# A change to a kernel

A Trainium2 kernel in Tile. Each change is traced through the code before it is run; then its result is given, and at the end why.

## The inputs

From the reference program:

~~~python
D_MODEL = 1024
BATCH = 1
SEQ = 512
DEPTH = 2
HEAD_DIM = 64
N_SLOTS = D_MODEL // HEAD_DIM
SB_HEADS = N_SLOTS // 2
SB_WIDTH = SB_HEADS * HEAD_DIM
DIFF_HEADS = N_SLOTS // 4
DIFF_VDIM = 2 * HEAD_DIM
DIFF_WIDTH = DIFF_HEADS * DIFF_VDIM
DIFF_QK_WIDTH = DIFF_HEADS * 2 * HEAD_DIM
EVEN_IN = 3 * SB_WIDTH + 2 * DIFF_QK_WIDTH + DIFF_WIDTH
DIL_HEADS = N_SLOTS
ODD_IN = 3 * DIL_HEADS * HEAD_DIM
DIL_BRANCHES = ((128, 1), (512, 4), (2048, 16))
W_MAX = 2048
Q_BLOCK = 128
NUM_BUCKETS = 32
MAX_DISTANCE = 128
D_FF = 4 * D_MODEL
PLE_DIM = 256
N_EVEN = (DEPTH + 1) // 2
N_ODD = DEPTH // 2
NORM_EPS = 1e-6
SUBLN_EPS = 1e-5
NEG = -1e30
kernel_name = "hybrid_stickbreak_diff_dilated_trunk"
_drawn_inputs = setup_inputs
def setup_inputs(seed: int = 0) -> dict:
    key = jax.random.key(seed)
    ks = jax.random.split(key, 24)
    nrm = jax.random.normal
    f32 = jnp.float32
    D = D_MODEL
    return {
        "x": nrm(ks[0], (BATCH, SEQ, D), f32),
        "p": nrm(ks[1], (DEPTH, BATCH, SEQ, PLE_DIM), f32),
        "t5_table": 0.5 * nrm(ks[2], (NUM_BUCKETS, N_SLOTS), f32),
        "w_in_even": nrm(ks[3], (N_EVEN, D, EVEN_IN), f32) * D ** -0.5,
        "w_out_even": nrm(ks[4], (N_EVEN, SB_WIDTH + DIFF_WIDTH, D), f32) * (SB_WIDTH + DIFF_WIDTH) ** -0.5,
        "lambda_q1": 0.1 * nrm(ks[5], (N_EVEN, HEAD_DIM), f32),
        "lambda_k1": 0.1 * nrm(ks[6], (N_EVEN, HEAD_DIM), f32),
        "lambda_q2": 0.1 * nrm(ks[7], (N_EVEN, HEAD_DIM), f32),
        "lambda_k2": 0.1 * nrm(ks[8], (N_EVEN, HEAD_DIM), f32),
        "subln_g": 1.0 + 0.02 * nrm(ks[9], (N_EVEN, DIFF_VDIM), f32),
        "w_in_odd": nrm(ks[10], (N_ODD, D, ODD_IN), f32) * D ** -0.5,
        "w_out_odd": nrm(ks[11], (N_ODD, DIL_HEADS * HEAD_DIM, D), f32) * (DIL_HEADS * HEAD_DIM) ** -0.5,
        "norm_mix_g": 1.0 + 0.02 * nrm(ks[12], (DEPTH, D), f32),
        "norm_mlp_g": 1.0 + 0.02 * nrm(ks[13], (DEPTH, D), f32),
        "w_mlp_up": nrm(ks[14], (DEPTH, D, D_FF), f32) * D ** -0.5,
        "w_mlp_down": nrm(ks[15], (DEPTH, D_FF, D), f32) * D_FF ** -0.5,
        "norm_ple_g": 1.0 + 0.02 * nrm(ks[16], (DEPTH, D), f32),
        "w_ple_gate": nrm(ks[17], (DEPTH, D, D), f32) * D ** -0.5,
        "w_ple_proj": nrm(ks[18], (DEPTH, PLE_DIM, D), f32) * PLE_DIM ** -0.5,
        "final_norm_g": 1.0 + 0.02 * nrm(ks[19], (D,), f32),
    }
def setup_inputs(seed=0):
    import zlib
    import numpy as np
    out = dict(_drawn_inputs(seed))
    spreads = {}
    factors = {'lambda_q1': 8.0,
     'lambda_k2': 2.956,
     'subln_g': 5.209,
     'norm_mix_g': 2.82,
     'norm_mlp_g': 2.744,
     'norm_ple_g': 8.0,
     'final_norm_g': 2.841}
    for name, (base, spread) in spreads.items():
        noise = np.random.default_rng([zlib.crc32(name.encode()), seed]).standard_normal(out[name].shape)
        drawn = base * np.exp(spread * noise) if base else spread * noise
        out[name] = __import__('jax').numpy.asarray(drawn.astype(out[name].dtype))
    for name, factor in factors.items():
        out[name] = (out[name] * factor).astype(out[name].dtype)
    return out
~~~

## The kernel

This version passes the check below. Parts that the changes do not touch are left out, as marked.

~~~python
import math
from contextlib import ExitStack
from itertools import chain
import numpy as np
import concourse.bass as bass
import concourse.tile as tile
from concourse import mybir
from concourse.masks import make_identity
from concourse._compat import with_exitstack
F32 = mybir.dt.float32
F32R = mybir.dt.float32r
I32 = mybir.dt.int32
AF = mybir.ActivationFunctionType
ALU = mybir.AluOpType
AX = mybir.AxisListType
P = 128
D = 1024
S = 512
KT = D // P
QT = S // P
HD = 64
FF = 4 * D
PLE = 256
DEPTH = 2
NORM_EPS = 1e-6
SUBLN_EPS = 1e-5
LAMBDA_INIT = 0.8 - 0.6 * math.exp(-0.3 * 0)
BIG = 1e30
UL = 640
LOAD = (3, 1)
SHIFT = 96
COMBINE = ((0,), (1,), (2, 3), ())
WARM = 10
PVLAG = 2
GROUPS = ((2, 3, 0, 1), (0, 1, 2, 3))
SEVEN = {(1, 0), (1, 1), (1, 2), (2, 0), (2, 1), (2, 2), (3, 0), (3, 1)}
def _bucket(dist):
    n = np.maximum(dist, 0)
    nf = np.maximum(n, 1).astype(np.float32)
    large = 16 + (np.log(nf / np.float32(16)) / np.float32(math.log(8.0)) * np.float32(16)).astype(np.int32)
    return np.where(n < 16, n, np.minimum(large, 31))
# ... lines 42 to 61 left out
):
    nc = tc.nc
    uid = [0]
    def nm(s):
        uid[0] += 1
        return f"{s}_{uid[0]}"
    cpool = ctx.enter_context(tc.tile_pool(name="cpool", bufs=1))
    dpool = ctx.enter_context(tc.tile_pool(name="dpool", bufs=1, space=bass.MemoryType.DRAM))
    wpool = ctx.enter_context(tc.tile_pool(name="wpool", bufs=2))
    apool = ctx.enter_context(tc.tile_pool(name="apool", bufs=8))
    spool = ctx.enter_context(tc.tile_pool(name="spool", bufs=8))
    psum = ctx.enter_context(tc.tile_pool(name="psum", bufs=2, space=bass.MemoryType.PSUM))
    def const(shape, name, dtype=F32):
        return cpool.tile(shape, dtype, tag=name, name=name)
    T_BUFS = {"rs0": 1, "rs1": 1, "e": 5, "tmp": 1, "tmp2": 3}
    mix = []
    def t2k(tag, pool=None, dtype=F32):
        return (pool or (mix[0] if tag in ("tmp", "tmp2") else spool)).tile([P, S], dtype, tag=tag, name=nm(tag), bufs=T_BUFS.get(tag, 2))
    def col(name="c"):
        return mix[1].tile([P, 6], F32, tag="col", name=nm(name), bufs=10)
    PS_BUFS = {"mm": 2, "sc": 2, "tp": 2, "pv": 2}
    def ps(tag):
        return psum.tile([P, S], F32, tag=tag, name=nm(tag), bufs=PS_BUFS[tag])
    wide = ["mm", "mm", "sc", "sc", "tp", "tp", "pv", "pv"]
    wide_i = [0]
    def ps_wide():
        t = ps(wide[wide_i[0] % 8])
        wide_i[0] += 1
        return t
    lo_eng = [nc.gpsimd]
    def wload(src):
        raw = wpool.tile([P, src.shape[-1]], F32, tag="raw", name=nm("raw"), bufs=2)
        load[:] = [nc.sync.dma_start(raw, src).ins]
        return raw
    load = []
    def wsplit(raw, i, nk, n, pool=None):
        bufs = 4
        hi = (pool or wpool).tile([P, nk, n], F32R, tag="wh", name=nm("wh"), bufs=bufs)
        lo = (pool or wpool).tile([P, nk, n], F32R, tag="wl", name=nm("wl"), bufs=bufs)
# ... lines 101 to 111 left out
    def block(src, nk, n):
        raw = wload(src)
        return [wsplit(raw, i, nk, n) for i in range(src.shape[-1] // (nk * n))]
    warm_end = []
    def mm3(acc, lh, ll, rh, rl, start, stop, again=False):
        mm = nc.tensor.matmul(acc, lh, rh, start=start, stop=False, skip_group_check=again)
        if warm_end:
            order(mm.ins, warm_end.pop())
        nc.tensor.matmul(acc, lh, rl, start=False, stop=False, skip_group_check=again)
        return mm.ins, nc.tensor.matmul(acc, ll, rh, start=False, stop=stop, skip_group_check=again).ins
    def lin(acc, wh, wl, ahl, k0, nk, start=True, stop=True):
        for k in range(nk):
            ah, al = ahl[k0 + k]
            mm3(acc, wh[:, k], wl[:, k], ah, al, start and k == 0, stop and k == nk - 1)
    def lin_units(accs, ws, ahl, k0, nk, outer):
        pairs = [(i, k) for k in range(nk) for i in range(len(accs))] if outer else \
            [(i, k) for i in range(len(accs)) for k in range(nk)]
        for i, k in pairs:
            ah, al = ahl[k0 + k]
            mm3(accs[i], ws[i][0][:, k], ws[i][1][:, k], ah, al, k == 0, k == nk - 1)
            yield 2.0
    def run(units):
        for _ in units:
            pass
    LEAD = 8.0
    def interleave(units, total, steps):
        spent, at = -LEAD, 0
        for cost in units:
            spent += cost
            while at < len(steps) and at * (total - LEAD) < spent * len(steps):
                steps[at]()
                at += 1
        for step in steps[at:]:
            step()
    last_split, last_lo = [], []
    def split_tile(src, scale=None, bufs=8, behind=()):
        hi = apool.tile([P, S], F32R, tag="hi", name=nm("hi"), bufs=bufs)
        lo = apool.tile([P, S], F32R, tag="lo", name=nm("lo"), bufs=bufs)
        if scale is None:
            a = nc.scalar.activation(hi, src, AF.Copy)
            b = nc.vector.tensor_tensor(lo, src, hi.bitcast(F32), op=ALU.subtract)
            for later, earlier in zip((a, b), behind):
                order(later.ins, earlier)
        else:
            last_split[:] = [nc.scalar.activation(hi, src, AF.Copy, scale=scale).ins]
            last_lo[:] = [nc.vector.scalar_tensor_tensor(lo, src, scale, hi.bitcast(F32), op0=ALU.mult, op1=ALU.subtract).ins]
        return hi, lo
# ... lines 159 to 168 left out
    nc.vector.memset(eps_s, SUBLN_EPS)
    def rsqrt(y, t, mean, eps, eps_t, scale=1.0, tables=None):
        ln = nc.scalar.activation(y, mean, AF.Ln, bias=eps_t, scale=scale)
        if tables is not None:
            order(ln.ins, tables)
        ex = nc.scalar.activation(y, y, AF.Exp, scale=-0.5)
        nc.vector.tensor_tensor(t, y, y, op=ALU.mult)
        nc.vector.scalar_tensor_tensor(t, mean, eps / scale, t, op0=ALU.add, op1=ALU.mult)
        root[:] = [ex.ins, nc.vector.scalar_tensor_tensor(y, t, 3.0 / scale, y, op0=ALU.subtract, op1=ALU.mult).ins]
    root = []
    def use_tables(after):
        ins = nc.scalar.preload_act_table_set("natural_log_exp_and_others").ins
        for a in after:
            order(ins, a)
        return ins
    def order(later, earlier):
        tc.add_manual_dep(
            later, earlier.name,
            mybir.DependencyInfo(mybir.DependencyClass.NoSync, mybir.DependencyReason.DATA),
            reason="activation tables")
    late_add, gate = [], []
    class Norm:
        def __init__(self, kind, layer):
            self.kind, self.layer, self.hl, self.acc, self.adds = kind, layer, {}, None, []
        def done(self, k, stats=True, dma=None, defer=None):
            self.hl[k] = split_tile(h[k], gcol(self.kind, self.layer, k))
            if stats:
                self.stats(k, dma=dma, defer=defer)
        def stats(self, k, after=(), dma=None, defer=None):
            sq = dma if dma is not None and self.acc is not None else t2k("e" if self.acc else f"rs{(self.kind + self.layer) % 2}")
            act = nc.scalar.activation(sq, h[k], AF.Square)
# ... lines 200 to 210 left out
            else:
                add = nc.vector.tensor_tensor(self.acc, self.acc, sq, op=ALU.add)
                self.adds.append(add.ins)
                for a in late_add:
                    order(add.ins, a)
        def finish(self, tables=None, tag="tp"):
            mp = ps(tag)
            hi, lo = t2k("e", dtype=F32R), t2k("e", dtype=F32R)
            nc.scalar.activation(hi, self.acc, AF.Copy)
            nc.vector.tensor_tensor(lo, self.acc, hi.bitcast(F32), op=ALU.subtract)
            nc.tensor.matmul(mp, ones_r, hi, start=True, stop=False)
            nc.tensor.matmul(mp, ones_r, lo, start=False, stop=True)
            rsqrt(self.acc, t2k("e"), mp, NORM_EPS, eps_n, tables=tables)
            return self.acc
        def parts(self):
            return [self.hl[k] for k in range(KT)]
    def newton(y, x, t):
        nc.vector.tensor_tensor(t, y, y, op=ALU.mult)
        nc.vector.scalar_tensor_tensor(t, t, -0.5, x, op0=ALU.mult, op1=ALU.mult)
        nc.vector.scalar_tensor_tensor(y, t, 1.5, y, op0=ALU.add, op1=ALU.mult)
    def rsqrt_cols(dst, x, t):
        nc.vector.tensor_scalar(dst.bitcast(I32), x.bitcast(I32), 1, None, op0=ALU.arith_shift_right)
        nc.vector.tensor_scalar(
            dst.bitcast(I32), dst.bitcast(I32), -1, 0x5F3759DF, op0=ALU.mult, op1=ALU.add)
        for _ in range(3):
            newton(dst, x, t)
    def tok_cols(rstd):
        rp = ps("tp")
        for t in range(QT):
            nc.tensor.transpose(rp[:, t * P:(t + 1) * P], rstd[:, t * P:(t + 1) * P], ident)
        rc = mix[1].tile([P, QT], F32, tag="rcol", name=nm("rcol"), bufs=2)
        nc.vector.tensor_scalar(rc, rp.rearrange("p (t c) -> p t c", c=P)[:, :, 0], -0.5, None, op0=ALU.mult)
        return rc
    hall = const([P, KT, S], "h")
    h = [hall[:, k] for k in range(KT)]
    def gcol(kind, layer, k):
        j = 16 * kind + 8 * layer + k
        return gcols[:, j:j + 1]
# ... lines 249 to 253 left out
    for _ in range(WARM):
        warm_end[:] = [nc.tensor.matmul(warm[:, 0:P], ident, ident, start=True, stop=True).ins]
    norm = Norm(0, 0)
    raw0 = wpool.tile([P, 2 * KT * P], F32, tag="raw", name=nm("raw"), bufs=2)
    raw0v = raw0.rearrange("p (i k c) -> p i k c", i=2, k=KT)
    src0 = w_in[0, 0].rearrange("p (i k c) -> p i k c", i=2, k=KT)
    blk0 = [tuple(wpool.tile([P, KT, P], F32R, tag=t, name=nm(t), bufs=4) for t in ("wh", "wl")) for _ in range(2)]
# ... lines 261 to 266 left out
    for k in range(KT):
        norm.done(k, stats=False)
        if k in chunks:
            for i, (hi, lo) in enumerate(blk0):
                ck = chunks[k]
                nc.scalar.activation(hi[:, ck], raw0v[:, i, ck], AF.Copy)
                nc.vector.tensor_tensor(lo[:, ck], raw0v[:, i, ck], hi[:, ck].bitcast(F32), op=ALU.subtract)
    urow = dpool.tile([2, 16, UL], F32, tag="urow", name="urow")
    def prepare():
        a, b, c, d = (mix[0].tile([P, S], F32, tag="bias", name=nm("prep"), bufs=4) for _ in range(4))
# ... lines 277 to 286 left out
        for c0, src, offm in ((0, a[0:32], (b[0:16], c[0:16])),
                              (512, d[0:32, 0:128], (d[0:16, 128:256], d[0:16, 256:384]))):
            up = ps("pv" if c0 == 0 else "tp")[0:16, 0:src.shape[-1]]
            nc.tensor.matmul(up, d[0:32, 384:400], src, start=True, stop=True)
            for l in range(2):
                nc.vector.scalar_tensor_tensor(offm[l], up, -1.0, offm[l], op0=ALU.mult, op1=ALU.add)
# ... lines 293 to 296 left out
        nc.vector.tensor_tensor(neglam, lsum[:, 1:2], lsum[:, 0:1], op=ALU.subtract)
        nc.vector.tensor_scalar(neglam, neglam, -LAMBDA_INIT, None, op0=ALU.add)
        nc.vector.tensor_scalar(gsub, gcols[:, 48:49], -0.5 * (D // P) * (1.0 - LAMBDA_INIT), None, op0=ALU.mult)
    pjd = dpool.tile([DEPTH, KT, P, S], F32, tag="pjd", name="pjd")
    def ple_units(layer):
        raw = wpool.tile([P, 2 * KT * P], F32, tag="raw", name=nm("raw"), bufs=2)
        nc.sync.dma_start(raw[:, 0:2 * S].rearrange("p (k c) -> p k c", k=2), pT[layer].rearrange("k p c -> p k c"))
        ph, pl = wsplit(raw, 0, 2, S)
        raw = wload(w_proj[layer])
        for c in range(2):
            wh, wl = wsplit(raw, c, 2, 512)
            for i in range(4):
# ... lines 309 to 316 left out
                t = mix[0].tile([P, S], F32, tag="bias", name=nm("pjt"), bufs=4) if i % 2 else t2k("tmp2")
                nc.scalar.activation(t, acc, AF.Copy)
                nc.sync.dma_start(pjd[layer, 4 * c + i], t)
                while late_copies and i == 3:
                    late_copies.pop()()
    late_copies = []
    KLB = 2
    kl_i = [0]
    def mixer(layer, norm, nxt):
        st = ExitStack()
        mpool = st.enter_context(tc.tile_pool(name=f"mpool{layer}", bufs=2))
        small = st.enter_context(tc.tile_pool(name=f"small{layer}", bufs=2))
        mix[:] = [mpool, small]
        klz = [[mpool.tile([P, S], F32R, tag=f"klz{s}{x}", name=nm("klz"), bufs=1) for x in range(KLB)]
# ... lines 331 to 334 left out
        NSLOT = 13
        pth = [mpool.tile([P, NSLOT, P], F32R, tag=f"pth{i}", name=nm("pth"), bufs=1) for i in range(2)]
        ptl = [mpool.tile([P, NSLOT, P], F32R, tag=f"ptl{i}", name=nm("ptl"), bufs=1) for i in range(2)]
# ... lines 338 to 340 left out
        keep = [] if layer else [small.tile([P, S + 8], F32, tag=f"keep{x}", name=nm("keep"), bufs=1) for x in range(2)]
        keep_i = [0]
        if keep:
            diag = mpool.tile([P, S], F32, tag="diag", name=nm("diag"), bufs=1)
# ... lines 345 to 350 left out
        def statistics():
            if not layer:
                for k in range(KT):
                    norm.stats(k, last_split)
            stat["rstd"] = norm.finish(use_tables(sig_tail) if layer else None)
        nblk = [0]
        def next_block():
            nblk[0] += 1
            return w_in[layer, nblk[0] - 1]
        first = []
        lead_in = ["sc", "sc", "mm", "mm", "pv", "tp"]
        oT = [mpool.tile([P, S], F32, tag=f"o{k}", name=nm("o"), bufs=1) for k in range(KT)]
        def project(g, cur):
            kind = "dil" if layer else ("sb" if g < 2 else "diff")
            start = not first
            first.append(g)
            v = mpool.tile([P, QT, 512], F32R, tag="v", name=nm("v"), bufs=2)
            def values():
                raw = wload(next_block())
                banks = [ps(lead_in.pop(0)) if start else ps("mm") for _ in range(QT // 2)]
                accs = [b[:, c:c + 256] for b in banks for c in (0, 256)]
                for half in range(2):
                    wh, wl = wsplit(raw, half, 4, 256)
                    if half and "rcol" not in stat:
                        stat["rcol"] = tok_cols(stat["rstd"])
                    for t in range(QT):
# ... lines 377 to 384 left out
            def evacuate_values(t0, accs):
                made = []
                for t, acc in enumerate(accs, t0):
# ... lines 388 to 390 left out
                    else:
                        src = acc.rearrange("p (a c) -> p a c", a=4)
                        vv = v[:, t, :].rearrange("p (a b c) -> p a b c", a=4, b=2)
                        vh, vl = vv[:, :, 0, :], vv[:, :, 1, :]
                    nc.scalar.activation(vh, src, AF.Copy, scale=sc)
                    made.append((vl, src, sc, vh))
                for vl, src, sc, vh in made:
                    nc.vector.scalar_tensor_tensor(vl, src, sc, vh.bitcast(F32), op0=ALU.mult, op1=ALU.subtract)
            heads = []
            def queries_keys():
                qscale = -0.5 * HD ** -0.5 if kind == "sb" else 0.5 * HD ** -0.5
                qk, waiting = [], []
                for isq in (True, False):
                    src = next_block()
                    lo_eng[0] = nc.vector if start else nc.gpsimd
# ... lines 406 to 408 left out
                    if start and isq:
                        yield from lin_units(accs, blk, ahl, 0, KT, True)
                        waiting = accs
                        continue
                    if start and not layer:
                        prepare()
                    for i, acc in enumerate(accs):
                        yield from lin_units([acc], [blk[i]], ahl, 0, KT, False)
                        if waiting:
                            statistics()
                            for x, held in enumerate(waiting):
                                evacuate(True, x, held, qk, qscale)
                            waiting = []
                        evacuate(isq, i, acc, qk, qscale)
            def evacuate(isq, i, acc, qk, qscale):
                rstd = stat["rstd"]
                late = not isq and i and layer == 0 and g in groups[2:]
                f = t2k("tmp") if late else acc
                nc.vector.scalar_tensor_tensor(f, acc, qscale if isq else -0.5, rstd, op0=ALU.mult, op1=ALU.mult)
                ends = [(slice(0, 64), slice(64, 128)), (slice(64, 128), slice(0, 64))]
                if isq:
                    qq = [mpool.tile([P, S], F32R, tag="qq", name=nm("qq"), bufs=5) for _ in ends]
                    for q, (a, b) in zip(qq, ends):
                        nc.scalar.activation(q[a], f[a], AF.Copy)
                    for q, (a, b) in zip(qq, ends):
                        nc.vector.tensor_tensor(q[b], f[a], q[a].bitcast(F32), op=ALU.subtract)
# ... lines 435 to 437 left out
                khs = [mpool.tile([P, S], F32R, tag="kh", name=nm("kh"), bufs=5) for _ in ends]
                kl_i[0] += 1
                def copies(which):
                    for s in which:
                        a, b = ends[s]
                        nc.scalar.activation(khs[s][a], f[a], AF.Copy)
                        nc.scalar.activation(khs[s][b], f[a], AF.Copy)
                    for s in which:
                        a = ends[s][0]
                        nc.vector.tensor_tensor(kls[s][a], f[a], khs[s][a].bitcast(F32), op=ALU.subtract)
# ... lines 448 to 461 left out
        def scores(hd, i):
            q, kh, kl = hd
            n = max(256, P * (i + 1))
            sp = ps("sc")
            qs = slice(i * P, (i + 1) * P)
            nc.tensor.matmul(sp[:, 0:n], q[:, qs], kh[:, 0:n], start=True, stop=False)
            nc.tensor.matmul(sp[:, 0:n], q[:, qs], kl[:, 0:n], start=False, stop=True)
            return sp
        def load_bias(slot):
            bt = mpool.tile([P, S], F32, tag="bias", name=nm("bias"), bufs=4)
            src = bass.AP(tensor=urow.tensor, offset=urow.offset + (layer * 16 + slot) * UL + 1, ap=[[1, P], [1, S]])
            nc.sync.dma_start(bt, src)
            return bt
        def soft(hd, bt, i, mn, s):
            n = P * (i + 1)
            sp = scores(hd, i)
            e = t2k("e")
            nc.vector.tensor_tensor_reduce(
                e[:, 0:n], sp[:, 0:n], bt[:, 0:n][:, ::-1], op0=ALU.add, op1=ALU.min,
                scale=1.0, scalar=3e38, accum_out=mn)
            nc.scalar.activation(e[:, 0:n], e[:, 0:n], AF.Exp, scale=-1.0, bias=mn, accum_out=s)
            return e
        def transpose(e, i):
            tp = ps("tp")
            for j in range(i + 1):
                nc.tensor.transpose(tp[:, j * P:(j + 1) * P], e[:, j * P:(j + 1) * P], ident)
            return tp
        def transposed(tp, i, pt):
            n = P * (i + 1)
            src = tp[:, 0:n].rearrange("p (j c) -> p j c", c=P)
            dh = pth[pt][:, i:i + 3 * i + 1:3, :]
            dl = ptl[pt][:, i:i + 3 * i + 1:3, :]
            a = nc.scalar.activation(dh, src, AF.Copy)
            evicts[:] = [a.ins, nc.vector.tensor_tensor(dl, src, dh.bitcast(F32), op=ALU.subtract).ins]
        evicts = []
        def pv(parts):
            op = ps("pv")
            nmm = len(parts) * QT
            c = 0
            for j in range(QT):
                s0, q0 = (11, 256) if j == 3 else (4 * j, P * j)
                for stat, pt in parts:
                    mov = pt[:, s0:3 * j + 4, :].rearrange("p a b -> p (a b)")
                    nc.tensor.matmul(op[:, q0:S], stat(j), mov, start=c == 0, stop=c == nmm - 1)
                    c += 1
            return op
        def attend(g, kind, v, heads):
            LAG = 3
# ... lines 510 to 513 left out
            def weights(x, i, evict):
# ... lines 515 to 529 left out
                if kind == "dil":
# ... lines 531 to 536 left out
                    nc.vector.reciprocal(r, s)
                    nc.scalar.activation(e[:, 0:n], e[:, 0:n], AF.Copy, scale=r)
                    return e
                evict()
# ... lines 541 to 545 left out
                nc.scalar.activation(e[:, 0:n], sp[:, 0:n], AF.Sigmoid)
                sg = nc.scalar.activation(kn, sp[:, 0:n], AF.Sigmoid, scale=-1.0)
                sig_tail[:] = [sg.ins]
                kr = kn[:, ::-1]
# ... lines 550 to 552 left out
            def combine(x):
                hi, lo = pth[pts[x]], ptl[pts[x]]
                if kind == "diff":
# ... lines 556 to 558 left out
                    o = oT[2 * g + x]
                    nc.scalar.activation(o, op, AF.Copy)
                    hi, rs, lo = t2k("tmp2", dtype=F32R), t2k("tmp2"), t2k("tmp2", dtype=F32R)
                    nc.scalar.activation(rs, op, AF.Square)
                    nc.scalar.activation(hi, rs, AF.Copy)
                    nc.vector.tensor_tensor(lo, rs, hi.bitcast(F32), op=ALU.subtract)
                    squares[x] = hi, rs, lo
# ... lines 566 to 570 left out
                o = oT[2 * g + x // 2]
                nc.scalar.activation(o[a], op[b], AF.Copy)
                nc.vector.tensor_tensor(o[a], op[a], o[a], op=ALU.add)
            def subnorm(x):
                o = oT[2 * g + x]
                hi, rs, lo = squares.pop(x)
                mp = ps("pv")
                nc.tensor.matmul(mp, ones_r, hi, start=True, stop=False)
                nc.tensor.matmul(mp, ones_r, lo, start=False, stop=True)
                rsqrt(rs, t2k("tmp2"), mp, SUBLN_EPS, eps_s, scale=float(D // P))
                nc.vector.scalar_tensor_tensor(o, o, gsub, rs, op0=ALU.mult, op1=ALU.mult)
            def step(n):
                m = n - LAG
                evict = lambda: None
                if 0 <= m < QT * nh:
                    tp = transpose(ready.pop(m), m % QT)
# ... lines 587 to 599 left out
        tiles = [2 * g + d for g in groups for d in range(2)]
        ohl = []
        def spread(units, every):
            for x, cost in enumerate(units):
                if x % every == 0 and len(ohl) < 6:
                    ohl.append(split_tile(oT[tiles[len(ohl)]]))
                yield cost
        def out_first(behind=()):
            for c in range(4):
                blk = block(w_outa[layer, c], 6, P)
                accs = [ps("mm") for _ in range(2)]
                for k, i in [(k, i) for k in range(6) for i in range(2)] if c == 0 else \
                        [(k, i) for i in range(2) for k in range(6)]:
                    if k == len(ohl):
                        ohl.append(split_tile(oT[tiles[k]], behind=behind if k else ()))
                    mm3(accs[i], blk[i][0][:, k], blk[i][1][:, k], *ohl[k], k == 0, k == 5)
                    yield 2.0
                    if k == 5:
                        nc.vector.tensor_tensor(h[2 * c + i], h[2 * c + i], accs[i], op=ALU.add)
# ... lines 619 to 640 left out
    HW = S // 2
    T1, B11, T3, B21, B22, T2, T4 = range(7)
    A22, A11, A21, A12 = range(4)
    part_d = dpool.tile([DEPTH, QT, P, D], F32, tag="part", name="part")
    def mlp(layer, fpool, norm, nxt):
        ahl = norm.parts()
        rstd, hidden, combos, nat, low, high = [], {}, [], [], [], []
        NCH = 4
        def quarter(dtype=F32):
            return fpool.tile([P, 2, S], dtype, tag="q", name=nm("q"), bufs=3)
        def differences(u):
            nc.vector.tensor_tensor(u[:, 0], u[:, 0], u[:, 1], op=ALU.subtract)
            nc.vector.tensor_tensor(u[:, 1], u[:, 3], u[:, 1], op=ALU.subtract)
            nc.vector.scalar_tensor_tensor(u[:, 3], u[:, 0], -1.0, u[:, 3], op0=ALU.mult, op1=ALU.subtract)
            nc.vector.scalar_tensor_tensor(u[:, 2], u[:, 3], -1.0, u[:, 2], op0=ALU.mult, op1=ALU.subtract)
        def combine_inputs(m):
            u = quarter().rearrange("p a c -> p (a c)").rearrange("p (a c) -> p a c", a=4)
            for j in range(2):
                k = 2 * m + j
                nc.scalar.activation(
                    u[:, 2 * j:2 * j + 2].rearrange("p a c -> p (a c)"), h[k], AF.Copy, scale=gcol(1, layer, k))
            differences(u)
            hi, lo = (fpool.tile([P, SHIFT * (not m and t == "th") + 4 * HW], F32R, tag=f"{t}{m}", name=nm(t), bufs=1)[:, -4 * HW:]
                      .rearrange("p (a c) -> p a c", a=4) for t in ("th", "tl"))
            nc.scalar.activation(hi, u, AF.Copy)
            nc.vector.tensor_tensor(lo, u, hi.bitcast(F32), op=ALU.subtract)
            (h0, l0), (h1, l1) = ahl[2 * m], ahl[2 * m + 1]
# ... lines 668 to 670 left out
        def split(src, pair=None):
            hi, lo = pair or [wpool.tile([P, 2, S], F32R, tag=t, name=nm(t), bufs=4) for t in ("wh", "wl")]
            high[:] = [nc.scalar.activation(hi, src, AF.Copy).ins]
            low[:] = [nc.vector.tensor_tensor(lo, src, hi.bitcast(F32), op=ALU.subtract).ins]
            return hi, lo
        def up_products(ch, c, u):
            rv = wload(w_up[layer, 4 * ch + c]).rearrange("p (s c) -> p s c", s=4)
            s13, s24, one = quarter(), quarter(), quarter(F32R)
            nc.vector.tensor_tensor(s13, rv[:, A22:A11 + 1], rv[:, A21:A21 + 1].to_broadcast([P, 2, S]), op=ALU.add)
            nc.vector.tensor_tensor(s24[:, 0], s13[:, 0], rv[:, A11], op=ALU.add)
            nc.vector.tensor_tensor(s24[:, 1], s24[:, 0], rv[:, A12], op=ALU.add)
            w41 = split(rv[:, A22:A11 + 1])
            w2 = split(rv[:, A12:A12 + 1], (one[:, 0:1], one[:, 1:2]))
            for a in last_snap:
                order(high[0], a)
            last_snap.clear()
            w24 = split(s24)
            w13 = split(s13)
            run0, first, second = (ps_wide()[:, 0:HW] for _ in range(3))
            snaps = [t2k(f"rs{layer % 2}"), t2k("e")]
            def product(acc, w, x, t, start, stop):
                for k in range(4):
                    cols = slice(k * P, k * P + P)
                    mm3(acc, w[0][:, x, cols], w[1][:, x, cols], *combos[k][t], start and k == 0, stop and k == 3, again=not start)
            def snap(x, acc):
                t = snaps[x // 2][:, (x % 2) * HW:(x % 2) * HW + HW]
                nc.scalar.activation(t, acc, AF.Copy)
                return t
            left, right = rstd[0][:, 0:HW], rstd[0][:, HW:S]
            product(run0, w41, 1, B11, True, True)
            s1 = snap(0, run0)
            product(first, w2, 0, B21, True, True)
            product(run0, w24, 0, T2, False, True)
            s2 = snap(1, run0)
            nc.vector.tensor_tensor(u[:, B11], first, s1, op=ALU.add)
            product(second, w13, 0, T1, True, True)
            r5 = snap(2, second)
            product(run0, w13, 1, T3, False, True)
            s3 = snap(3, run0)
            product(second, w24, 1, B22, False, True)
            nc.vector.tensor_tensor(u[:, B22], s3, r5, op=ALU.add)
            nc.vector.scalar_tensor_tensor(u[:, B22], u[:, B22], 0.0, right, op0=ALU.min, op1=ALU.mult)
            nc.vector.tensor_tensor(u[:, T3], second, s2, op=ALU.add)
            top, bottom = (u[:, x:x + 2].rearrange("p a c -> p (a c)") for x in (B11, B21))
            chain = [nc.vector.scalar_tensor_tensor(top, top, 0.0, rstd[0], op0=ALU.max, op1=ALU.mult).ins]
            chain.append(nc.scalar.activation(top, top, AF.Square, scale=0.5).ins)
            product(run0, w41, 0, T4, False, True)
            chain.append(nc.vector.scalar_tensor_tensor(u[:, B21], run0, 0.0, left, op0=ALU.min, op1=ALU.mult).ins)
            chain.append(nc.scalar.activation(bottom, bottom, AF.Square, scale=0.5).ins)
            return chain
        def up(ch, c):
            if (ch, c) not in SEVEN:
                blk = block(w_up[layer, 4 * ch + c], KT, P)
                accs = [ps_wide() for _ in range(2)]
                run(lin_units(accs, blk, ahl, 0, KT, ch == 0 and c == 0))
                if not rstd:
                    rstd.append(norm.finish(use_tables(sig_tail) if layer == 0 else None))
            uh, ul = (fpool.tile([P, 7, HW], F32R, tag=t, name=nm(t), bufs=4) for t in ("uh", "ul"))
            u = fpool.tile([P, 7, HW], F32, tag="u", name=nm("u"), bufs=1)
            if (ch, c) in SEVEN:
                chain = up_products(ch, c, u)
            else:
                chain = []
                for i, acc in enumerate(accs):
                    ui = u[:, B11 + 2 * i:B11 + 2 * i + 2].rearrange("p a c -> p (a c)")
                    chain.append(nc.vector.scalar_tensor_tensor(ui, acc, 0.0, rstd[0], op0=ALU.max, op1=ALU.mult).ins)
                    chain.append(nc.scalar.activation(ui, ui, AF.Square, scale=0.5).ins)
            nc.vector.tensor_tensor(
                u[:, T1:T3 + 1:2], u[:, B11:B22 + 1:3], u[:, T3:T3 + 1].to_broadcast([P, 2, HW]), op=ALU.subtract)
            nc.vector.scalar_tensor_tensor(
                u[:, T2], u[:, T1], -1.0, u[:, B22], op0=ALU.mult, op1=ALU.subtract)
            t4 = nc.vector.scalar_tensor_tensor(
                u[:, T4], u[:, T2], -1.0, u[:, B21], op0=ALU.mult, op1=ALU.subtract)
            for x in (slice(0, 3), slice(3, 7)) if (ch, c) == (0, 3) else (slice(0, 7),):
                nc.scalar.activation(uh[:, x], u[:, x], AF.Copy)
                part = nc.vector.tensor_tensor(ul[:, x], u[:, x], uh[:, x].bitcast(F32), op=ALU.subtract)
            hidden[ch, c] = (uh, ul, part.ins, chain[0], chain[3], t4.ins)
        def load_parts():
            for t in range(QT):
                x = fpool.tile([P, D], F32, tag=f"tl{t}", name=nm("nat"), bufs=1)
                order(nc.sync.dma_start(x, part_d[layer, t]).ins, load[0])
                nat.append(x)
        def add_state(t):
            for i in range(2):
                tp = ps_wide()
                for k in range(4):
                    nc.tensor.transpose(tp[:, k * P:k * P + P], h[4 * i + k][:, t * P:t * P + P], ident)
                x = nat[t][:, i * S:i * S + S]
                nc.vector.tensor_tensor(x, x, tp, op=ALU.add)
        def turn(i, t, banks):
            for k in range(4):
                x, y = (t, k) if layer < DEPTH - 1 else (k, t)
                nc.tensor.transpose(banks[x][:, y * P:y * P + P], nat[t][:, i * S + k * P:i * S + k * P + P], ident)
            if layer < DEPTH - 1:
                to = hall[:, 4 * i:4 * i + 4, t * P:t * P + P]
                nc.vector.tensor_tensor(to, to, banks[t].rearrange("p (k c) -> p k c", k=4), op=ALU.add)
        def turned(i, banks):
            for k in range(4):
                if layer < DEPTH - 1:
                    nxt.done(4 * i + k)
                else:
                    nxt.hl[4 * i + k] = split_tile(banks[k], gcol(2, layer, 4 * i + k))
        def squares(i, t):
            nc.scalar.activation(t2k("e"), nat[t][:, i * S:i * S + S], AF.Square, accum_out=ssq[0][:, i, t:t + 1])
        ssq, last_snap = [], []
        def down(ch):
            first, last = ch == 0, ch == NCH - 1
            src = w_down[layer, ch].rearrange("p (b s a c) -> p b s a c", b=2, s=4, a=2)
            raws = [wpool.tile([P, 2 * KT * P], F32, tag="raw", name=nm("raw"), bufs=2).rearrange("p (s a c) -> p s a c", s=2, a=2)
                    for _ in range(2)]
            wts = [{A22: raws[0][:, 0], A21: raws[0][:, 1], A11: raws[1][:, 0], A12: raws[1][:, 1]},
                   {a: quarter() for a in (A11, A22, A21)}]
            def fetch(b, a):
                load[:] = [nc.sync.dma_start(wts[b][a], src[:, b, a]).ins]
            for b in range(2):
                for a in (A22, A21, A11):
                    fetch(b, a)
            fetch(0, A12)
            parts, banks = {}, {}
            adding = {} if first else dict(accum_op=ALU.add)
            def take(b, a, key):
                parts[key, b] = split(wts[b][a])
            def put(b, a, c):
                return nc.vector.tensor_tensor(wts[b][a], wts[b][a], wts[b][c], op=ALU.add).ins
            def product(key, b, t, bank, tag=None, rows=False):
                start = bank not in banks
                if start:
                    banks[bank] = [ps(tag) if last else ps_wide() for _ in range(2)]
                wh, wl = parts[key, b]
                pairs = [(m, x) for x in range(2) for m in range(2)] if rows else [(m, x) for m in range(2) for x in range(2)]
                for m, x in pairs:
                    uh, ul = hidden[ch, 2 * b + m][:2]
                    tk = slice(x * P, x * P + P)
                    mm3(banks[bank][x], uh[:, t, tk], ul[:, t, tk], wh[:, m], wl[:, m], start and m == 0, b == 1 and m == 1,
                        again=key in "637")
            def collect(bank, i, js, sign, add=True):
                for x in range(2):
                    e = t2k("e")
                    nc.scalar.activation(e, banks[bank][x], AF.Copy, scale=sign)
                    for j in js:
                        to = nat[2 * j + x][:, i * S:i * S + S] if last else part_d[layer, 2 * j + x, :, i * S:i * S + S]
                        (nc.gpsimd if add else nc.sync).dma_start(to, e, **(dict(accum_op=ALU.add) if add else {}))
            def settle(bank, i, js, op=ALU.add):
                for j in js:
                    for x in range(2):
                        to = nat[2 * j + x][:, i * S:i * S + S]
                        nc.vector.tensor_tensor(to, to, banks[bank][x], op=op)
                        if layer == DEPTH - 1:
                            squares(i, 2 * j + x)
            after = hidden[ch, 3][2]
            take(0, A22, "4")
            take(0, A11, "1")
            put(0, A22, A21)
            take(0, A22, "5")
            if first:
                take(0, A12, "2")
            take(1, A11, "1")
            take(1, A22, "4")
            product("4", 0, T4, "4", "mm")
            product("1", 0, B11, "0", "tp")
            product("5", 0, T1, "2", "sc")
            if first:
                product("2", 0, B21, "1", "mm")
            s2a = put(0, A22, A11)
            if first:
                order(s2a, hidden[ch, 3][5])
            take(0, A22, "6")
            product("1", 1, B11, "0")
            collect("0", 0, (0,), 1.0, ch > 0)
            order(put(1, A22, A21), after)
            take(1, A22, "5")
            if first:
                after = low[0]
            product("4", 1, T4, "4")
            if last:
                settle("4", 1, (0,), ALU.subtract)
            s2b = put(1, A22, A11)
            if not first:
                take(0, A12, "2")
            take(1, A22, "6")
            product("6", 0, T2, "0")
            order(put(1, A21, A11), s2b)
            wts[1][A12] = quarter()
            fetch(1, A12)
            order(put(0, A21, A11), after)
            product("5", 1, T1, "2")
            if last:
                settle("2", 1, (1,), ALU.subtract)
            product("6", 1, T2, "0")
            if first or last:
                collect("0", 0, (1,), 1.0, last)
            else:
                held = fpool.tile([P, 7, HW], F32, tag="u", name=nm("held"), bufs=1)[:, 0:4].rearrange("p (x a) c -> p x (a c)", x=2)
                for x in range(2):
                    nc.scalar.activation(held[:, x], banks["0"][x], AF.Copy)
            take(0, A21, "7")
            if not first:
                product("2", 0, B21, "1", "mm")
            take(1, A21, "7")
            product("7", 0, T3, "0")
            take(1, A12, "2")
            product("7", 1, T3, "0")
            if last:
                settle("0", 1, (0, 1), ALU.subtract)
            else:
                u3 = [t2k("e") for _ in range(2)]
                for e, acc in zip(u3, banks["0"]):
                    last_snap[:] = [nc.scalar.activation(e, acc, AF.Copy).ins]
                for j, bank in ((1, "2"), (0, "4")):
                    for x in range(2):
                        e = t2k("e") if j else u3[x]
                        nc.vector.scalar_tensor_tensor(e, banks[bank][x], -1.0, u3[x], op0=ALU.mult, op1=ALU.subtract)
                        (nc.sync if first else nc.gpsimd).dma_start(part_d[layer, 2 * j + x, :, S:D], e, **adding)
            s4a = put(0, A22, A12)
            order(s4a, s2b)
            take(0, A22, "3")
            product("2", 1, B21, "1")
            if last:
                settle("1", 0, (0,))
                right = [ps(t) for t in ("pv", "pv", "tp", "tp")]
                for t in range(2):
                    turn(1, t, right)
            else:
                collect("1", 0, (0,), 1.0)
            put(1, A22, A12)
            take(1, A22, "3")
            product("3", 0, B22, "2")
            if last:
                for t in range(2, QT):
                    turn(1, t, right)
                turned(1, right)
                raw = wload(w_gate[layer, 0])
                n = (4, 256) if layer < DEPTH - 1 else (2, S)
                gate.append(wsplit(raw, 0, *n))
                gate.append(wsplit(raw, 1, *n))
            product("3", 1, B22, "2", rows=last)
            if first:
                collect("2", 0, (1,), 1.0)
            elif not last:
                for x in range(2):
                    e = t2k("e")
                    nc.vector.tensor_tensor(e, held[:, x], banks["2"][x], op=ALU.add)
                    nc.gpsimd.dma_start(part_d[layer, 2 + x, :, 0:S], e, accum_op=ALU.add)
            if not last:
                return
            left = [ps(t) for t in (("mm", "mm", "pv", "pv") if layer < DEPTH - 1 else ("mm", "mm", "pv", "pv"))]
            for t in range(2):
                turn(0, t, left)
            def rest():
                settle("2", 0, (1,))
                for t in range(2, QT):
                    turn(0, t, left)
                turned(0, left)
            return rest
        for ch in range(NCH):
            for c in range(4):
                up(ch, c)
                if ch == 0:
                    for m in COMBINE[c]:
                        combine_inputs(m)
                if (ch, c) == LOAD:
                    load_parts()
                if layer == DEPTH - 1 and ch == NCH - 1 and c in (1, 2):
                    for t in range(2):
                        add_state(2 * c - 2 + t)
            if ch == NCH - 1:
                pj = []
                for x in range(4):
                    t = fpool.tile([P, 2, S], F32, tag=f"th{x}", name=nm("pj"), bufs=1)
                    for y in range(2):
                        pj.append(t[:, y])
                if layer == DEPTH - 1:
                    gb = fpool.tile([P, 7, HW], F32, tag="u", name=nm("gb"), bufs=1).rearrange("p a c -> p (a c)")[:, 0:D]
                    ssq.append(fpool.tile([P, 2, QT], F32, tag="ssqn", name=nm("ssqn"), bufs=1))
            rest = down(ch)
        for x, t in enumerate(pj):
            nc.sync.dma_start(t, pjd[layer, x])
# ... lines 948 to 952 left out
    def ple_t(layer, norm, nxt, pj, rest, quarter):
        ahl = norm.hl
        accs = [[ps(t) for _ in range(2)] for t in ("tp", "sc")]
        def contract(c, half, blk):
            wh, wl = blk
            for i, acc in enumerate(accs[c]):
                for k in range(4):
                    ah, al = ahl[4 - 4 * half + k]
                    cols = slice(i * P, i * P + P)
                    mm3(acc, wh[:, k, cols], wl[:, k, cols], ah, al, half == 0 and k == 0, half == 1 and k == 3)
        def close(c, rstd):
            for i, acc in enumerate(accs[c]):
                k = 2 * c + i
                gt = quarter()[:, 0]
                nc.vector.tensor_tensor(gt, acc, rstd, op=ALU.mult)
                sg = nc.scalar.activation(gt, gt, AF.Sigmoid, scale=-0.5)
                sig_tail[:] = [sg.ins]
                nc.vector.tensor_tensor(gt, gt, pj[k], op=ALU.mult)
                nc.vector.tensor_tensor(h[k], h[k], gt, op=ALU.add)
                nxt.done(k)
# ... lines 973 to 975 left out
        raw = wload(w_gate[layer, 1])
# ... lines 977 to 991 left out
    def ple_final(layer, fpool, norm, pj, rest, quarter, hk, gb, ssqn):
        ahl = norm.hl
        ssq = [fpool.tile([P, 3], F32, tag=f"ssq{t}", name=nm("ssq"), bufs=1) for t in range(QT)]
        scaled = []
        def finish(t, r, left, right):
            scaled[:] = [nc.scalar.activation(hk[t][:, 0:512], hk[t][:, 0:512], AF.Copy, scale=r).ins]
            nc.vector.scalar_tensor_tensor(
                hk[t][:, 512:1024], hk[t][:, 512:1024], r, gb[:, 512:1024], op0=ALU.mult, op1=ALU.mult)
            if right is None:
                left.dma_start(out[0, t * P:(t + 1) * P, :], hk[t])
            else:
                left.dma_start(out[0, t * P:(t + 1) * P, 0:512], hk[t][:, 0:512])
                right.dma_start(out[0, t * P:(t + 1) * P, 512:1024], hk[t][:, 512:1024])
        def spare(src):
            hi, lo = (fpool.tile([P, 7, HW], F32R, tag=t, name=nm(t), bufs=4)[:, 0:4].rearrange("p a c -> p (a c)")
                      .rearrange("p (a c) -> p a c", a=2) for t in ("uh", "ul"))
            src = src.rearrange("p (a c) -> p a c", a=2)
            nc.scalar.activation(hi, src, AF.Copy)
            nc.vector.tensor_tensor(lo, src, hi.bitcast(F32), op=ALU.subtract)
            return hi, lo
        tags = iter(["tp", "tp", "sc", "sc", "mm", "mm", "pv", "pv", "tp"])
        rcol = []
        for c in range(2):
# ... lines 1015 to 1021 left out
            def contract(t, b, i):
                tk = slice(t * P, (t + 1) * P)
                c0, n = parts[t][i]
                wh, wl = gw[b]
                for k in range(2):
                    ah, al = ahl[(2 * b + k + 4) % KT]
                    mm3(accs[t][i][:, 0:n], ah[:, tk], al[:, tk], wh[:, k, c0:c0 + n], wl[:, k, c0:c0 + n],
                        b == 0 and k == 0, b == 3 and k == 1)
            if c == 0:
# ... lines 1031 to 1035 left out
                mean, rc, w = (fpool.tile([P, QT], F32, tag=f"rc{x}", name=nm("rc"), bufs=1) for x in range(3))
# ... lines 1037 to 1039 left out
            for t in range(QT):
                last = c == 1 and t == QT - 1
                for i, (c0, n) in enumerate(parts[t]):
# ... lines 1043 to 1046 left out
                    hs = hk[t][:, 512 * c + c0:512 * c + c0 + n]
                    sg = nc.scalar.activation(gt, accs[t][i][:, 0:n], AF.Sigmoid, scale=rc[:, t:t + 1])
                    if scaled and (t <= QT - 2 or i == len(parts[t]) - 1):
                        order(scaled.pop(), sg.ins)
                    nc.vector.tensor_tensor(gt, gt, pj[4 * c + t][:, c0:c0 + n], op=ALU.mult)
                    ad = nc.vector.tensor_tensor(hs, hs, gt, op=ALU.add)
                    sq = ssq[t][:, c + i:c + i + 1]
                    if last:
                        nc.vector.tensor_tensor_reduce(
                            gt, hs, hs, op0=ALU.mult, op1=ALU.add, scale=1.0, scalar=0.0, accum_out=sq)
                    else:
                        nc.scalar.activation(gt, hs, AF.Square, accum_out=sq)
# ... lines 1059 to 1061 left out
                m, r, w = (fpool.tile([P, 1], F32, tag="fin", name=nm("fin"), bufs=6) for _ in range(3))
# ... lines 1063 to 1065 left out
                small.tensor_scalar(m, m, 1.0 / D, NORM_EPS, op0=ALU.mult, op1=ALU.add)
                if not last:
                    rsqrt_cols(r, m, w)
                    finish(t, r, nc.sync, nc.sync)
        tables = use_tables([sg.ins])
        ln = nc.scalar.activation(r, sq[:, 2:3], AF.Ln, scale=1.0 / D, bias=m)
        order(ln.ins, tables)
        nc.scalar.activation(r, r, AF.Exp, scale=-0.5)
        nc.vector.scalar_tensor_tensor(m, sq[:, 2:3], 1.0 / D, m, op0=ALU.mult, op1=ALU.add)
        newton(r, m, w)
        finish(QT - 1, r, nc.scalar, nc.sync)
    sig_tail, ahead = [], [blk0]
    for layer in range(DEPTH):
# ... lines 1079 to 1081 left out
        with tc.tile_pool(name=f"fpool{layer}", bufs=1) as fpool:
# ... lines 1083 to 1089 left out
def _pack(w, rows, c0, n, subs, split_rows=False):
    t = np.stack([w[r * P:(r + 1) * P, c0:c0 + n] for r in rows], axis=1)
    if split_rows:
        t = t.reshape(P, subs, len(rows) // subs, n)
    else:
        t = t.reshape(P, len(rows), subs, n // subs).transpose(0, 2, 1, 3)
    return t.reshape(P, -1)
def _pack4(w, r0, c0):
    t = w[r0 * P:(r0 + 8) * P, c0:c0 + 2 * P].reshape(4, 2, P, 2, P)
    return np.stack([t[:, j, :, i].transpose(1, 0, 2) for i, j in ((1, 1), (0, 0), (1, 0), (0, 1))], axis=1).reshape(P, -1)
def _pack_down(w, r0):
    t = w[r0 * P:(r0 + 8) * P].reshape(2, 2, 2, P, 2, S)
    return np.stack([t[:, :, j, :, i].transpose(2, 0, 1, 3) for i, j in ((1, 1), (0, 0), (1, 0), (0, 1))], axis=2).reshape(P, -1)
def _feeds(a):
    tiles = [[2 * g + d for g in gs for d in range(2)] for gs in GROUPS]
# ... lines 1105 to 1107 left out
    for layer, w in enumerate((a["w_in_even"][0], a["w_in_odd"][0])):
        blocks = []
        for j, g in enumerate(GROUPS[layer]):
# ... lines 1111 to 1116 left out
            qk = [_pack(w, all8, c, 256, 2) for c in (q, k)]
            vv = [_pack(w, all8, v, 256, 2, True)]
            blocks += vv + qk if j else qk + vv
        w_in.append(blocks)
# ... lines 1121 to 1125 left out
    feeds = {
# ... lines 1127 to 1134 left out
        "w_up": np.array([[_pack4(up[l], 0, 256 * c) if divmod(c, 4) in SEVEN else _pack(up[l], all8, 256 * c, 256, 2)
                           for c in range(16)] for l in layers]),
        "w_down": np.array([[_pack_down(down[l], 8 * ch) for ch in range(4)] for l in layers]),
        "w_gate": np.array([[np.concatenate([_pack(gate[0], hf, 256 * c, 256, 1) for c, hf in pairs], axis=1) for pairs in (
            ((0, halves[0]), (1, halves[0])), ((0, halves[1]), (1, halves[1])),
            ((2, halves[0]), (2, halves[1])), ((3, halves[0]), (3, halves[1])))],
                            [_pack(gate[1], hf, 512 * c, 512, 2, True) for c in range(2) for hf in halves]]),
        "w_proj": np.array([_pack(proj[l], range(2), 0, D, 2) for l in layers]),
        "final_norm_g": a["final_norm_g"],
# ... lines 1144 to 1147 left out
_OUTS = [((1, S, D), "float32")]
def kernel(**inputs):
# ... lines 1150 to 1154 left out
    for name, a in _feeds({n: np.asarray(v) for n, v in inputs.items()}).items():
        arrays[f"in_{name}_dram"] = a
        args.append(nc.dram_tensor(f"in_{name}_dram", a.shape, mybir.dt.from_np(a.dtype), kind="ExternalInput").ap())
    for i, (shape, dtype) in enumerate(_OUTS):
        dt = mybir.dt.from_np(np.dtype(dtype))
        args.append(nc.dram_tensor(f"out_{i}_dram", shape, dt, kind="ExternalOutput").ap())
# ... lines 1161 to 1165 left out
~~~

## The check

Each version is built for the chip and then run in the instruction-level simulator with its race detector on. The run must end, and the outputs must be finite and agree with the reference within bounds. A version can fail by a data race, a semaphore race, a deadlock, NaN or inf, wrong values, a read of memory that it has not written, or a refusal by the build. The simulator fills memory that was never written with NaN and refuses most reads of bytes that still belong to an earlier tile. Tile gives a tile its slot at its first write; tiles of one tag take their slots in the order in which the code first writes them, while other ready work may be reordered; a deadlock over slots is found when the kernel is built. The race detector takes semaphore waits and drains, with what follows from them, as order. Queue order serves between TensorE's matmuls and transposes, except in the row-tile case below; on another engine it does not order a compute instruction's write after an earlier compute instruction's read, whatever the distance. It also counts as data races, when nothing orders them, two engines on one PSUM bank and 32-partition quadrant, reads included; two matmuls from different row tiles of one tiling mode into one bank and quadrant; and two Pool instructions in which different Q7 cores both read or both write the same 16 partitions, the cores being counted from each operand's start partition. A wait on an engine's compute instruction covers its earlier compute instructions. Most reads of SBUF or PSUM bytes last written under another tensor's name are refused, padding included.

## Change 1, to the kernel above

~~~diff
--- before.py
+++ after.py
@@ -803,10 +803,12 @@
                     tk = slice(x * P, x * P + P)
                     mm3(banks[bank][x], uh[:, t, tk], ul[:, t, tk], wh[:, m], wl[:, m], start and m == 0, b == 1 and m == 1,
                         again=key in "637")
-            def collect(bank, i, js, sign, add=True):
+            def collect(bank, i, js, sign, add=True, behind=None):
                 for x in range(2):
                     e = t2k("e")
-                    nc.scalar.activation(e, banks[bank][x], AF.Copy, scale=sign)
+                    a = nc.scalar.activation(e, banks[bank][x], AF.Copy, scale=sign)
+                    if behind is not None:
+                        order(a.ins, behind)
                     for j in js:
                         to = nat[2 * j + x][:, i * S:i * S + S] if last else part_d[layer, 2 * j + x, :, i * S:i * S + S]
                         (nc.gpsimd if add else nc.sync).dma_start(to, e, **(dict(accum_op=ALU.add) if add else {}))
@@ -834,22 +836,23 @@
             s2a = put(0, A22, A11)
             if first:
                 order(s2a, hidden[ch, 3][5])
-            take(0, A22, "6")
             product("1", 1, B11, "0")
-            collect("0", 0, (0,), 1.0, ch > 0)
             order(put(1, A22, A21), after)
             take(1, A22, "5")
+            collect("0", 0, (0,), 1.0, ch > 0, high[0])
             if first:
                 after = low[0]
             product("4", 1, T4, "4")
             if last:
                 settle("4", 1, (0,), ALU.subtract)
             s2b = put(1, A22, A11)
+            take(0, A22, "6")
+            order(low[0], s2b)
             if not first:
                 take(0, A12, "2")
             take(1, A22, "6")
             product("6", 0, T2, "0")
-            order(put(1, A21, A11), s2b)
+            order(put(1, A21, A11), after if first else s2b)
             wts[1][A12] = quarter()
             fetch(1, A12)
             order(put(0, A21, A11), after)
@@ -882,7 +885,8 @@
                         nc.vector.scalar_tensor_tensor(e, banks[bank][x], -1.0, u3[x], op0=ALU.mult, op1=ALU.subtract)
                         (nc.sync if first else nc.gpsimd).dma_start(part_d[layer, 2 * j + x, :, S:D], e, **adding)
             s4a = put(0, A22, A12)
-            order(s4a, s2b)
+            if not first:
+                order(s4a, s2b)
             take(0, A22, "3")
             product("2", 1, B21, "1")
             if last:
~~~

### Trace

1. Hunks, in order.
 - `collect` gains `behind=None`. It keeps the ACT instruction in `a` and may call `order(a.ins, behind)`. It touches tag "e" (5 slots), the `banks` PSUM tiles and `part_d` or `nat`.
 - `take(0, A22, "6")` leaves its place after `s2a`. `collect("0", 0, (0,), ...)` moves behind `take(1, A22, "5")` and is ordered after `high[0]`.
 - `take(0, A22, "6")` reappears after `s2b`, with `order(low[0], s2b)`. Tags "wh" and "wl" (4 slots each) are touched.
 - `put(1, A21, A11)` is ordered after `after` when `first`, else after `s2b`.
 - `order(s4a, s2b)` is dropped when `first`.

2. New names and operands. `a.ins` is an ACT instruction. `high[0]` is set in `split` by `high[:] = [nc.scalar.activation(...).ins]`, also ACT. The argument is evaluated at the call, just after `take(1, A22, "5")`, so it is the hi copy of "5", half 1. `low[0]` right after `take(0, A22, "6")` is the Vector subtract of that take, and `s2b` is the `.ins` that `put` returns, also Vector. `order` uses `earlier.name`, which each has. Every earlier instruction is traced before its later one, and each pair shares an engine. Operands and shapes are unchanged.

3. Does `take(0, A22, "6")` still read the right sum? Writers of `wts[0][A22]`: the fetch, then `put(0, A22, A21)`, then `s2a = put(0, A22, A11)`, later `s4a = put(0, A22, A12)`. The lines crossed by the move are `product("1", 1, ...)`, `put(1, A22, A21)`, `take(1, A22, "5")`, `collect`, `product("4", 1, ...)`, the optional `settle`, and `s2b`. All weight writes among them go to `wts[1]`, which are separate quarter tiles. The value read is A22+A21+A11 in both versions, and `s4a` still comes after. Tile tracks the read before `s4a` writes as a WAR dependency. Closed by `s2a` standing above and `s4a` below.

4. Does `after = low[0]` still name the same instruction? Formerly the order of takes was "6" of half 0, then "5" of half 1, then the assignment. Now it is "5" of half 1, then `collect`, then the assignment. `collect` calls no `split`, so `low[0]` is "5" of half 1 in both versions.

5. Does `collect` still copy bank "0" at the right moment? It must see `product("1", 0)` and `product("1", 1)` but not `product("6", 0)`. The new text is `product("1", 1, B11, "0")`, the put, the take, `collect`, `product("4", 1, T4, "4")`, and only later `product("6", 0, T2, "0")`. Bank "4" is another pair of PSUM tiles. PE writes to bank "0" by "6" wait for the ACT read through Tile's WAR tracking, and this covers the engine-against-engine bank collision the Trainium skill warns of on its PSUM page. No value or collision fault there.

6. Slots of "wh"/"wl" for `first` (ch 0). Write key and half as 40 for "4" half 0. New order: 40, 10, 50, 20, 11, 41, 51, 60, 61, 70, 71, 21, 30, 31.
 - The first four take four free slots (after up's are released).
 - 11 needs 40 released by `product("4", 0)`; 41 needs 10; 51 needs 50; 60 needs 20, whose `product("2", 0)` stands above.
 - 61 needs 11, used by `product("1", 1)` above; 70 needs 41, `product("4", 1)` above; for 71, `product("5", 1)`, which frees 51, stands above.
 - For 21, `product("6", 0)`, which frees 60, stands above; 30 needs 61; 31 needs 70, `product("7", 0)` above.
 Each release is by a product earlier in code than the waiting take.

7. Slots for ch 1, 2 and 3: 40, 10, 50, 11, 41, 51, 60, 20, 61, 70, 71, 21, 30, 31. Here 41 needs 40, 51 needs 10, 60 needs 50, 20 needs 11 (`product("1", 1)`), 61 needs 41 (`product("4", 1)`), and for 70 and 71, `product("5", 1)` and `product("6", 0)`, which free 51 and 60, stand above. Then 21: `product("2", 0, ...)`, which frees 20, stands between `take(0, A21, "7")` and `take(1, A21, "7")`, so it precedes. For 30, `product("6", 1, T2, "0")`, which frees 61, stands above, and 31 needs 70. No slot cycle.

8. Could the new edges close a cycle? `low` of 60 waits for `s2b`. `s2b` needs the reads of `wts[1][A22]` by 51, the fetch of A11, and nothing of 60 or 20 except that in chunk 0 20 is first written before 51. 51 needs `put(1, A22, A21)`, which waits for `hidden[ch, 3][2]`, from up, and for 41's reads. `product("5", 0)` and `product("1", 0)`, which free the slots for 51, need only takes ahead of it. The `collect` copies wait for `high` of 51, and that does not depend on bank "0" or on an "e" slot. `product("6", 0)` waits for both `collect` and 60, with neither waiting back. The graph stays acyclic.

9. Tag "e": does the move change the order of first writes? Between the old and new places of `collect` stand only a put and a take, using "q"/raw and "wh"/"wl". For the last chunk of layer 1, `settle("4", 1, ...)` runs `squares`, which writes "e"; it still comes after `collect`. The two `collect` slots are freed by their DMAs, which need no later "e". Order and counts stand.

10. `put(1, A21, A11)` when `first` may now run before `s2b`. `s2b` writes `wts[1][A22]` and reads `wts[1][A11]`; the put writes `wts[1][A21]` and reads A11. The shared bytes are only read. The earlier reader of A21, `put(1, A22, A21)`, is above and tracked. `wts[1][A12] = quarter()` with its fetch needs one "q" slot; it waits for the release of A11 (or another quarter), which comes only after all accessors, `s2b` included. `s2b` does not wait for that fetch.

11. Removed `order(s4a, s2b)` when `first`. It was a NoSync edge, so no semaphore goes with it. `s4a` writes `wts[0][A22]`, `s2b` touches `wts[1]` only. Besides, `s4a` follows `low` of 60 as a WAR, and `low` of 60 follows `s2b`. The issue order is therefore kept anyway.

12. DRAM and `nat`. The `collect` DMAs write `part_d[layer, x, :, 0:S]`, plain in ch 0, accumulating later, or accumulate into `nat` in the last chunk. The order relative to `collect("1", 0, ...)` on the same bytes is unchanged in code, and `part_d` is a pool tile, so its write order is tracked. `settle("4", 1, ...)` touches columns S:D of `nat`, not 0:S. No new pair of accesses.

13. Same-engine neighbours. The relocated ACT copies and Vector subtracts work on tracked pool tiles, so semaphores come from Tile for RAW and WAR. The Trainium skill says a DRAIN does not make a Vector read-after-write safe, hence the waits matter; `s2a` to the later split is such a pair, and it is a data dependency on `wts[0][A22]`, not one of the NoSync edges. None of the altered NoSync edges was the sole guard of shared bytes. The left-out part of `wsplit` uses the same tags but is unaltered and is not guessed at.

14. Weighing. No fault was found. The riskiest place is the swap of slot order between "5" half 1 and "6" half 0 with the added edge to `s2b`, where a build deadlock could arise. It is closed by `product("5", 0, T1, "2", "sc")` and, in ch 0, `product("2", 0, ...)` standing above both takes, and by `s2b` needing nothing from "6". The forecast is a pass, with a small remainder for a scheduling deadlock.

Verdict before the run: it passes the check (chance of passing: 91 in 100).

### Result

The version passed the check.

## Why change 1 passed

A near version deadlocked:

~~~text
DeadlockException: Deadlock detected!
Tile pj_946_5500 (needed by I-5855, InstDMACopy from kernel.py::951) is waiting for a slot of tag 'th0' of pool 'fpool0' (bufs=1); all of that tag's slots are held by th_557_3031.
Tile pj_947_5501 (needed by I-5857, InstDMACopy from kernel.py::951) is waiting for a slot of tag 'th1' of pool 'fpool0' (bufs=1); all of that tag's slots are held by th_570_3114.
Tile pj_948_5502 (needed by I-5859, InstDMACopy from kernel.py::951) is waiting for a slot of tag 'th2' of pool 'fpool0' (bufs=1); all of that tag's slots are held by th_583_3197.
[cut]
~~~

From that version to this one:

~~~diff
--- before.py
+++ after.py
@@ -837,8 +837,6 @@
             if first:
                 order(s2a, hidden[ch, 3][5])
-            take(0, A22, "6")
             product("1", 1, B11, "0")
             order(put(1, A22, A21), after)
-            low6 = low[0]
             take(1, A22, "5")
             collect("0", 0, (0,), 1.0, ch > 0, high[0])
@@ -849,10 +847,11 @@
                 settle("4", 1, (0,), ALU.subtract)
             s2b = put(1, A22, A11)
-            order(low6, s2b)
+            take(0, A22, "6")
+            order(low[0], s2b)
             if not first:
                 take(0, A12, "2")
             take(1, A22, "6")
             product("6", 0, T2, "0")
-            order(put(1, A21, A11), s2b)
+            order(put(1, A21, A11), after if first else s2b)
             wts[1][A12] = quarter()
             fetch(1, A12)
@@ -887,5 +886,6 @@
                         (nc.sync if first else nc.gpsimd).dma_start(part_d[layer, 2 * j + x, :, S:D], e, **adding)
             s4a = put(0, A22, A12)
-            order(s4a, s2b)
+            if not first:
+                order(s4a, s2b)
             take(0, A22, "3")
             product("2", 1, B21, "1")
~~~

The easiest break was a cycle through the "wl" slots and the new edge to `s2b`. `s2b = put(1, A22, A11)` overwrites `wts[1][A22]`, so it must wait until `take(1, A22, "5")` has read it, its Vector subtract included. That subtract first-writes a "wl" tile, and tiles of one tag are first written in code order.

Here `take(0, A22, "6")` stands after `s2b`, so "5" half 1 takes its slot first. `order(low[0], s2b)` then holds back only something later.

In the near version `take(0, A22, "6")` stood above `take(1, A22, "5")`, while `order(low6, s2b)` held the lo of "6" behind `s2b`. The lo of "6" waited for `s2b`, `s2b` for the lo of "5" half 1, and that lo for the first write of the "wl" tile of "6". This closes already in chunk 0.

The printed part of the message names only `pj` tiles waiting for 'th0' to 'th2' of 'fpool0'. These are likely downstream: the `th` tiles feed `combos`, which later chunks' `up_products` still read, so they are never released. The cut part is not visible. The rule is the check's slot order plus the code's dependencies.

The trace in hindsight. The forecast was right. Step 8 decided it: `s2b` needs "nothing of 60 or 20" (the first write of 20 ahead of 51 in chunk 0 apart), and the slots for 51 "need only takes ahead of it"; step 14 named this place as the riskiest and closed it on the same ground. Recounted, the slot lists of steps 6 and 7 leave no cycle: with 4 slots and the products in code order, 60 takes over from 20 in chunk 0 and from 50 later, and the products that free a slot for 71 stand above it. Step 6's last sentence is false for 11 and 41: `product("4", 0, T4, "4", "mm")` and `product("1", 0, B11, "0", "tp")`, which free their slots, stand below both takes, and the slots still come free because those products read only 40 and 10. Step 8's remark that `high` of 51 does not depend on bank "0" is too strong: after chunk 0 its slot comes from 10, and in chunk 0 it follows 41, whose slot comes from 10, and so it depends on `product("1", 0)`, which writes that bank; that product stands above and does not wait for `collect`, so no cycle follows. Neither slip changes the verdict. Step 13 mentions the partly unseen `wsplit` but rests nothing on it. The pass settles the remaining doubt about a build deadlock; it settles nothing about timing on a chip.

To carry over. When an order edge is added from one tile's first write to a later instruction, check whether that instruction waits on the read made by another take of the same tag. If that other take comes later in code, the tag's first-write order closes a cycle; moving the held take below it opens the cycle.
